# A change to a kernel

A Trainium2 kernel in raw Bass. Each change is traced through the code before it is run; then its result is given, and at the end why.

## The inputs

From the reference program:

~~~python
D_MODEL = 1024
BATCH = 1
SEQ = 2048
DEPTH = 1
DEC_BATCH = 8
DEC_SEQ = 1
PAST_LEN = 4096
PAGE_SIZE = 128
HEAD_DIM = 64
Q_BLOCK = 128
EPS = 1e-6
NEG_INF = -1e30
SCALE = HEAD_DIM ** -0.5
F32 = jnp.float32
A_WINDOWS = (128, 512, 2048)
A_DILATIONS = (1, 4, 16)
A_HPG = 2
A_HEADS = A_HPG * len(A_WINDOWS)
A_WIDTH = A_HEADS * HEAD_DIM
B_HEADS = 4
B_WIDTH = B_HEADS * HEAD_DIM
FGATE_BIAS0 = 8.0
C_HEADS = 6
C_INNER = C_HEADS * HEAD_DIM
C_GROUPS = 2
C_STATE = 128
C_CONV = 4
C_CONV_DIM = C_INNER + 2 * C_GROUPS * C_STATE
C_CHUNK = 128
MIX_WIDTH = A_WIDTH + B_WIDTH + C_INNER
D_FF = 2816
FFN_CONV = 3
REL_BUCKETS = 32
REL_MAX_DIST = 2048
IN_SIZES = (A_WIDTH, A_WIDTH, A_WIDTH, B_WIDTH, B_WIDTH, B_WIDTH, B_HEADS, C_INNER, C_CONV_DIM, C_HEADS)
IN_COLS = sum(IN_SIZES)
IN_SPLITS = tuple(int(s) for s in np.cumsum(IN_SIZES)[:-1])
kernel_name = "hybrid_dilated_fox_ssd_decoder_step"
~~~

The reference program's inputs, by name, type and shape:

~~~text
x_prompt: float32 [1, 2048, 1024]
x_sample: float32 [8, 1, 1024]
cache_win0: float32 [1, 8, 128, 2, 2, 64]
cache_win1: float32 [1, 8, 512, 2, 2, 64]
cache_win2: float32 [1, 8, 2048, 2, 2, 64]
cache_fox_kv: float32 [1, 320, 128, 2, 4, 64]
cache_fox_logf: float32 [1, 320, 128, 4]
state_ssm: float32 [1, 8, 6, 64, 128]
state_ssm_conv: float32 [1, 8, 3, 896]
state_ffn_conv: float32 [1, 8, 2, 2816]
page_table: int32 [8, 32]
rel_bias: float32 [32, 6]
ln_mix_w: float32 [1, 1024]
w_in: float32 [1, 1024, 3210]
fox_fgate_b: float32 [1, 4]
ssm_conv_w: float32 [1, 4, 896]
ssm_conv_b: float32 [1, 896]
ssm_dt_bias: float32 [1, 6]
ssm_A_log: float32 [1, 6]
ssm_D: float32 [1, 6]
ssm_norm_w: float32 [1, 384]
w_out: float32 [1, 1024, 1024]
ln_ffn_w: float32 [1, 1024]
w_up: float32 [1, 1024, 5632]
ffn_conv_w: float32 [1, 3, 2816]
ffn_conv_b: float32 [1, 2816]
w_down: float32 [1, 2816, 1024]
final_norm_w: float32 [1024]
~~~

## The kernel

This version passes the check below. Parts that the changes do not touch are left out, as marked.

~~~python
from contextlib import ExitStack, contextmanager
import numpy as np
import concourse.bass as bass
from concourse import mybir
F32 = mybir.dt.float32
F32R = mybir.dt.float32r
BF16 = mybir.dt.bfloat16
I32 = mybir.dt.int32
ALU = mybir.AluOpType
ACT = mybir.ActivationFunctionType
AX = mybir.AxisListType
P = 128
D_MODEL = 1024
KT = D_MODEL // P
SEQ = 2048
DEC = 8
TILES = SEQ // P
# ... lines 18 to 22 left out
EPS = 1e-6
# ... lines 24 to 38 left out
FF_TILES = D_FF // P
# ... lines 40 to 49 left out
    def __init__(self, sem):
        self.sem, self.base, self.n = sem, 0, 0
# ... lines 52 to 54 left out
    def link(self, eng, ins):
        self.mark(ins)
        eng.wait_ge(self.sem, self.base + self.n)
    @contextmanager
    def loop(self, i, trips, per_trip):
        base = self.base + self.n
        self.base, self.n = i * per_trip + base, 0
        yield
        assert self.n == per_trip, (self.n, per_trip)
        self.base, self.n = base + trips * per_trip, 0
def over_tiles(eng, body, steps=None, per_pair=0):
# ... lines 66 to 79 left out
    return bass.AP(tensor=ap_tensor, offset=offset, ap=[[0, parts]] + dims)
class Beside:
    def __init__(self, steps):
        self.steps = steps
        self.next_slot = next(steps, None)
# ... lines 85 to 88 left out
    H = B_HEADS
    QB = 512
    AUG = 4
    blocks = [(h, q) for h in range(H) for q in range(4)]
    NBLK = len(blocks)
    size = [4 * (q + 1) for _, q in blocks]
    first = [sum(size[:b]) for b in range(NBLK + 1)]
# ... lines 96 to 126 left out
    RING = 11
# ... lines 128 to 132 left out
        def sb(name, shape, dt=F32):
            return ctx.enter_context(nc.sbuf_tensor(f"fp_{name}", shape, dt))
        def ps(name, shape):
            return ctx.enter_context(nc.psum_tensor(f"fp_{name}", shape, F32))
        def sem(name):
            return ctx.enter_context(nc.semaphore(f"fp_{name}"))
# ... lines 139 to 160 left out
        index = sb("index", [P, 2], I32)
# ... lines 162 to 212 left out
        stored = [sem("stored0"), sem("stored1")]
# ... lines 214 to 370 left out
            def sums(a):
                b, x = divmod(a, 2)
                v.wait_ge(p_ready, a + 1)
                if x == 0:
                    if b:
                        v.wait_ge(o_done, b)
                    v.tensor_scalar(p_row[:], extra[0:DEC, 0], consts[0:DEC, IDENT, b:b + 1], None, ALU.mult
                                    ).then_inc(own_ready, 1)
                    dve.link(v, v.reduce_sum(den_dec[:, b], p_dec[:, 0], AX.X))
                    dve.link(v, v.tensor_tensor(den_dec[0:1, b], den_dec[0:1, b], extra[0:1, 0], ALU.add))
                else:
                    v.reduce_sum(den_part[:], p_dec[:, 1], AX.X)
                    dve.link(v, v.tensor_tensor(den_dec[:, b], den_dec[:, b], extra[:, 1], ALU.mult))
                    dve.link(v, v.tensor_tensor(den_dec[:, b], den_dec[:, b], den_part[:], ALU.add))
# ... lines 385 to 748 left out
    H = C_HEADS
    HG = H // C_GROUPS
    with ExitStack() as ctx:
        def sb(name, shape, dt=F32):
            return ctx.enter_context(nc.sbuf_tensor(name, shape, dt))
        def sem(name):
            return ctx.enter_context(nc.semaphore(name))
# ... lines 756 to 807 left out
        y_ps = x_ps
# ... lines 809 to 817 left out
        setup, gates_a, gates_mm, gates_tmp, gates_exp, diag_ready = (sem(f"sp_{n}") for n in (
            "setup", "gates_a", "gates_mm", "gates_tmp", "gates_exp", "diag_ready"))
        landed = [sem("sp_landed0"), sem("sp_landed1")]
        stored = [sem("sp_stored0"), sem("sp_stored1")]
# ... lines 822 to 1257 left out
            def convolve(c, half):
                if c == 0:
                    pe.wait_ge(diag_ready, 1)
                pe.wait_ge(in_ready, 2 * c + half + 1)
                pe.wait_ge(halo_ready, c + 1)
                if half and c >= 1:
                    pe.wait_ge(cb_ready, c)
                for k in range(*((4, CT) if half else (XT, 4))):
                    at = conv_ps[:, k * P:(k + 1) * P]
                    pe.matmul(at, diag[:, k, C_CONV], consts[:, ONES], start=True, stop=False)
                    for j in range(C_CONV):
                        last = pe.matmul(at, diag[:, k, j], xT[:, c % 2, k, j:j + P], start=False,
                                         stop=(j == C_CONV - 1))
                last.then_inc(conv_done, 1)
# ... lines 1272 to 1362 left out
def newton(v, dve, rstd, mean, root, tmp):
    dve.link(v, v.reciprocal(rstd, root))
    dve.link(v, v.tensor_tensor(tmp, rstd, rstd, ALU.mult))
    dve.link(v, v.tensor_tensor(tmp, tmp, mean, ALU.mult))
    dve.link(v, v.tensor_scalar(tmp, tmp, -0.5, 1.5, ALU.mult, ALU.add))
    return v.tensor_tensor(rstd, rstd, tmp, ALU.mult)
def over_pipeline(eng, body, steps=None, per=0):
# ... lines 1370 to 1381 left out
def out_project(nc, ma, mb, mc, x_d, w_d, consts_d, norm_w_d, lnw_d, x2_d, h2_d):
    H2 = 2 * GROUPS
    with ExitStack() as ctx:
        def sb(name, shape, dt=F32):
            return ctx.enter_context(nc.sbuf_tensor(f"op_{name}", shape, dt))
        def ps(name, shape):
            return ctx.enter_context(nc.psum_tensor(f"op_{name}_ps", shape, F32))
        def sem(name):
            return ctx.enter_context(nc.semaphore(f"op_{name}"))
# ... lines 1391 to 1400 left out
        part = sb("part", [P, ALL_TILES, 2])
# ... lines 1402 to 1411 left out
        x2 = sb("x2", [P, 2, D_MODEL])
        xn = sb("xn", [P, D_MODEL])
        h2 = sb("h2", [P, 2, KT, P])
        sq = sb("sq", [P, 2])
        root = sb("root", [P, 2])
        rstd = sb("rstd", [P, 2])
        tmp = sb("tmp", [P, 2])
# ... lines 1419 to 1421 left out
        setup, shares_exp, factors, c_mean, c_rooted = (sem(n) for n in (
            "setup", "shares_exp", "factors", "c_mean", "c_rooted"))
# ... lines 1424 to 1433 left out
        squared = sem("squared")
        mean_ready = sem("mean_ready")
        rooted = sem("rooted")
# ... lines 1437 to 1467 left out
            def body(t, slot, use, first, last):
                if not last:
                    sp.wait_ge(m_turned, t + 1)
                    load(t + 1, 1 - slot)
                    sp.wait_ge(x2_ready, t + 1)
                    load_x(t + 1, 1 - slot)
# ... lines 1474 to 1529 left out
            def body(t, slot, use, first, last):
                if not last:
                    split(t + 1, 1 - slot)
                if not first:
                    norm(t - 1, 1 - slot)
                    store(t - 1, 1 - slot)
# ... lines 1536 to 1543 left out
        def _(v):
# ... lines 1545 to 1578 left out
            def residual(t, slot):
# ... lines 1580 to 1589 left out
                v.wait_ge(mean_ready, t + 1)
                v.wait_ge(rooted, t + 2)
# ... lines 1592 to 1601 left out
            def body(t, slot, use, first, last):
                if not last:
                    split(t + 1, 1 - slot)
                if not first:
                    use_now[0] = use - 1 if slot == 0 else use
                    residual(t - 1, 1 - slot)
                    weigh(t - 1, 1 - slot)
# ... lines 1609 to 1613 left out
        def _(pe):
            pe.sem_inc(turned, 1)
            pe.sem_inc(mm_done, 1)
# ... lines 1617 to 1630 left out
            def body(t, slot, use, first, last):
# ... lines 1632 to 1634 left out
                if not first:
                    pe.wait_ge(x2_ready, t)
                if first:
# ... lines 1638 to 1640 left out
                for b, k in order:
                    cs = slice(b * 512, (b + 1) * 512)
                    if first and b == 0:
                        pe.wait_ge(w_ready, k + 1)
                    pe.matmul(acc_ps[:, slot, b], m_hi[:, slot, k], w_hi[:, k, cs], start=(k == 0), stop=False)
                    pe.matmul(acc_ps[:, slot, b], m_hi[:, slot, k], w_lo[:, k, cs], start=False, stop=False)
                    mm = pe.matmul(acc_ps[:, slot, b], m_lo[:, slot, k], w_hi[:, k, cs], start=False,
                                   stop=(k == KT - 1))
                mm.then_inc(mm_done, 1)
                if not first:
# ... lines 1651 to 1676 stand in the diff
        up_raw = sb("up_raw", [P, 2, KT, 2 * P])
        up_hi = sb("up_hi", [P, 2, KT, 2 * P], F32R)
        up_lo = sb("up_lo", [P, 2, KT, 2 * P], F32R)
        dn_raw = sb("dn_raw", [P, 2, D_MODEL])
        dn_hi = sb("dn_hi", [P, 2, D_MODEL], F32R)
        dn_lo = sb("dn_lo", [P, 2, D_MODEL], F32R)
        small = sb("small", [P, 2, FFN_CONV + 1 + HALO * DEC])
        gate = sb("gate", [P, 2, HALO + NT])
        conv = sb("conv", [P, W])
# ... lines 1686 to 1701 stand in the diff
        dn_landed = [sem(f"dn_landed{k}") for k in range(2)]
        up_hi_ready, up_ready = sem("up_hi_ready"), sem("up_ready")
        dn_hi_ready, dn_ready = sem("dn_hi_ready"), sem("dn_ready")
        gated = sem("gated")
        gate_ready = sem("gate_ready")
# ... lines 1707 to 1856 stand in the diff
                        dve.link(v, v.tensor_scalar(conv[:, ws:w], before[0], taps[0], tap_b, ALU.mult, ALU.add))
                    for k in range(1, FFN_CONV):
# ... lines 1859 to 1954 stand in the diff
        def sb(name, shape, dt=F32):
            return ctx.enter_context(nc.sbuf_tensor(f"dd_{name}", shape, dt))
        def ps(name, shape):
            return ctx.enter_context(nc.psum_tensor(f"dd_{name}_ps", shape, F32))
        def sem(name):
            return ctx.enter_context(nc.semaphore(f"dd_{name}"))
        ones = sb("ones", [P, P])
# ... lines 1962 to 1979 left out
        den_mm, weighed, o_mm, done, stored = (sem(n) for n in ("den_mm", "weighed", "o_mm", "done", "stored"))
# ... lines 1981 to 1983 left out
        def _(sp):
# ... lines 1985 to 1992 left out
            sp.wait_ge(done, 1)
            for g in range(GROUPS):
                sp.dma_start(ma[0:DEC, g * P:(g + 1) * P].rearrange("(a b) c -> a b c", a=1), row[:, g]
                             ).then_inc(stored, 16)
                sp.dma_start(ma[0:DEC, A_WIDTH + 4 * g:A_WIDTH + 4 * g + 4].rearrange("(a b) c -> a b c", a=1),
                             stat[:, g]).then_inc(stored, 16)
            sp.wait_ge(stored, 32 * GROUPS)
# ... lines 2000 to 2069 left out
def ssd_decode(nc, pb, consts_d, conv_rows_d, conv_state_d, heads_d, gates, state_d, bounce_d,
               s_ssm_d, s_conv_d, mc):
    H = C_HEADS
    XT = C_INNER // P
    NCV = C_CONV - 1
    with ExitStack() as ctx:
        def sb(name, shape, dt=F32):
            return ctx.enter_context(nc.sbuf_tensor(f"sd_{name}", shape, dt))
        def ps(name, shape):
            return ctx.enter_context(nc.psum_tensor(f"sd_{name}_ps", shape, F32))
        def sem(name):
            return ctx.enter_context(nc.semaphore(f"sd_{name}"))
# ... lines 2082 to 2086 left out
        conv = sb("conv", [DEC, CONV_DIM])
        tmp = sb("tmp", [DEC, CONV_DIM])
# ... lines 2089 to 2099 left out
        y_ps = ps("y", [P, 512])
        landed, a_ready, exp_done, conv_ready, tanh_ready, bounced, bc_landed, spread_ready = (sem(n) for n in (
            "landed", "a_ready", "exp_done", "conv_ready", "tanh_ready", "bounced", "bc_landed", "spread_ready"))
        turned, state_ready, yT_ready, y_turned, y_ready, squared, stored, out_done = (sem(n) for n in (
            "turned", "state_ready", "yT_ready", "y_turned", "y_ready", "squared", "stored", "out_done"))
# ... lines 2105 to 2210 left out
def project(nc, w_a, w_b, xT_d, lnw_d, pa, pb, gate_bias_d, gates, logf_p_d, logf_s_d, logf_stored, mixes,
            windows_s, windows_p, fox_s, fox_p, new_rows, caches, windows_out, state_ffn_d, s_ffn_old_d, copied):
    columns = [(w_a, pa, at, n) for at, n in A_BLOCKS] + [(w_b, pb, at, n) for at, n in B_BLOCKS]
    NB = len(columns)
# ... lines 2215 to 2219 left out
    steps = [(half, b, i) for half in range(2) for b in range(NB) for i in range(HALF + 1 - half)]
# ... lines 2221 to 2231 left out
        half, b, i = steps[n]
# ... lines 2233 to 2237 left out
    with ExitStack() as ctx:
        def sb(name, shape, dt=F32):
            return ctx.enter_context(nc.sbuf_tensor(f"pj_{name}", shape, dt))
        def sem(name):
            return ctx.enter_context(nc.semaphore(f"pj_{name}"))
        h_hi = sb("h_hi", [P, KT, HT], F32R)
        h_lo = sb("h_lo", [P, KT, HT], F32R)
# ... lines 2245 to 2250 left out
        sq = sb("sq", [P, KT, P])
# ... lines 2252 to 2254 left out
        root = sb("root", [P, ALL_TILES])
        rstd = sb("rstd", [P, ALL_TILES])
        tmp = sb("tmp", [P, 1])
# ... lines 2258 to 2271 left out
        hs_ready, h_hi_ready, h_ready = sem("hs_ready"), sem("h_hi_ready"), sem("h_ready")
        squared, added, summed, mean_ready, rooted, rstd_ready = (sem(n) for n in (
            "squared", "added", "summed", "mean_ready", "rooted", "rstd_ready"))
# ... lines 2275 to 2514 left out
        def _(pe):
# ... lines 2516 to 2521 left out
            for n in range(N):
# ... lines 2523 to 2525 left out
                if b == 0:
                    pe.wait_ge(h_ready, t + 1)
# ... lines 2528 to 2543 left out
def finish(nc, edge, p_ffn_d, copied, copied_count, new_rows, new_rows_count):
    with ExitStack() as ctx:
        stored = ctx.enter_context(nc.semaphore("fi_stored"))
        block = ctx.enter_context(nc.Block())
        @block.sync
        def _(sp):
            sp.dma_start(p_ffn_d, edge[:]).then_inc(stored, 16)
            sp.wait_ge(stored, 16)
# ... lines 2552 to 2559 left out
def program(nc, i, o):
    def scratch(name, shape):
        return nc.dram_tensor(name, shape, F32, kind="Internal").ap()
    T = ALL_TILES * P
    pa, pb = scratch("proj_a", [T, COLS_A]), scratch("proj_b", [T, COLS_B])
    ma, mb, mc = scratch("mix_a", [T, MIX_A]), scratch("mix_b", [T, B_WIDTH]), scratch("mix_c", [T, MIX_C])
    x2, h2 = scratch("x2", [T, D_MODEL]), scratch("h2", [ALL_TILES, P, KT, P])
# ... lines 2567 to 2569 left out
    with ExitStack() as ctx:
        copied = ctx.enter_context(nc.semaphore("copied"))
        new_rows = ctx.enter_context(nc.semaphore("new_rows"))
        logf_landed = ctx.enter_context(nc.semaphore("logf_landed"))
        logf_stored = ctx.enter_context(nc.semaphore("logf_stored"))
        kept = (copied, new_rows, logf_landed, logf_stored)
        gates = ctx.enter_context(nc.sbuf_tensor("gates", [P, ALL_TILES, B_HEADS + C_HEADS], F32))
        edge = ctx.enter_context(nc.sbuf_tensor("edge", [P, FF_TILES, FFN_CONV - 1], F32))
        project(nc, i["w_a"], i["w_b"], i["xT"], i["ln_mix"], pa, pb, i["gate_bias"], gates, o["p_logf"], o["s_logf"],
                logf_stored, (ma, mb, mc), wins_s, wins_p, o["s_fox"], o["p_fox"], new_rows,
                caches, wins_s, i["state_ffn"], o["s_ffn_old"], copied)
        fox_stage(nc, pa, i["consts"], gates, mb, i["table"], i["index"], i["fox_kv"], i["fox_logf"], o["s_logf"],
                  logf_landed, logf_stored)
        clear_semaphores(nc, kept)
        local_stage(nc, pa, pb, i["consts"], i["rel"], i["dist_prompt"], toep, i["conv_cols"], i["heads"],
                    gates, ma, mc, o["p_ssm"], o["p_conv"])
        dilated_decode(nc, pa, i["consts"], i["rel"], i["dist_sample"], caches, ma)
        ssd_decode(nc, pb, i["consts"], i["conv_rows"], i["state_conv"], i["heads"], gates, i["state"], bounce,
# ... lines 2588 to 2596 stand in the diff
    far = 16 + (np.log(np.maximum(dist, 1).astype(np.float32) / 16) / np.log(128.0).astype(np.float32) * 16
                ).astype(np.int32)
    return np.where(dist < 16, dist, np.minimum(far, BUCKETS - 1))
def constant_arrays():
    r = np.arange(P)
    k, n = r[:, None], r[None]
    squares = np.stack([k == n, k <= n, k > n, np.where(n > k, NEG, 0), np.ones((P, P)),
                        (k // PAGES == n // PAGES) & (k > n)]).astype(np.float32)
    prompt = np.zeros((BUCKETS + 1, GROUPS, 3 * P), np.float32)
    sample = np.zeros((BUCKETS, GROUPS + 1, P), np.float32)
    for g, d in enumerate(DILATIONS):
        for x in range(3 * P):
            steps = 2 * P - 1 - x
            if 0 <= steps <= P:
                prompt[bucket(steps * d), g, x] = 1
# ... lines 2612 to 2615 left out
    sample[0, GROUPS] = 1
# ... lines 2617 to 2625 left out
    squares, prompt, sample = constant_arrays()
    split = lambda w, n: w.reshape(n, P).T
    conv_rows = np.concatenate([a["ssm_conv_w"][0], a["ssm_conv_b"]], 0)
    small = np.concatenate([a["ffn_conv_w"][0].reshape(FFN_CONV, FF_TILES, P).transpose(1, 2, 0),
                            a["ffn_conv_b"][0].reshape(FF_TILES, P, 1),
                            a["state_ffn_conv"][0].reshape(DEC, FFN_CONV - 1, FF_TILES, P).transpose(2, 3, 1, 0)
                            .reshape(FF_TILES, P, -1)], 2)
# ... lines 2633 to 2684 left out
~~~

## The check

Each version is built for the chip and then run in the instruction-level simulator with its race detector on. The run must end, and the outputs must be finite and agree with the reference within bounds. A version can fail by a data race, a semaphore race, a deadlock, NaN or inf, wrong values, a read of memory that it has not written, or a refusal by the build. The simulator fills memory that was never written with NaN and refuses most reads of bytes that still belong to an earlier tile.

## Change 1, to the kernel above

~~~diff
--- before.py
+++ after.py
@@ -1651,26 +1651,41 @@
                     turn_out(t - 1)
             over_pipeline(pe, body)
             turn_out(16)
-def channel_mixer(nc, tag, sample, first_tile, h2_d, x2_d, w_up_d, w_down_d, small_d, final_w_d,
-                  edge, y_p_d, y_s_d, s_gate_d):
-    TT = TILES // 2
-    NT = TT * P + (DEC if sample else 0)
-    widths = [344] * 3 if sample else [512] * 2
-    nb = len(widths)
-    at = [sum(widths[:b]) for b in range(nb + 1)]
-    assert at[nb] == NT
-    YT = TT + (1 if sample else 0)
-    NA = YT * P
-    W = widths[0]
+class Half:
+    def __init__(self, sample, first_tile, prior):
+        self.tt = TILES // 2
+        self.sample = sample
+        self.nt = self.tt * P + (DEC if sample else 0)
+        self.widths = [344] * 3 if sample else [512] * 2
+        self.nb = len(self.widths)
+        self.at = [sum(self.widths[:b]) for b in range(self.nb + 1)]
+        assert self.at[self.nb] == self.nt
+        self.tiles = [(first_tile + i, i * P, P) for i in range(self.tt)] + ([(0, self.tt * P, DEC)] if sample else [])
+        self.yt = len(self.tiles)
+        blocks = prior.nb * FF_TILES if prior else 0
+        ahead = prior.nb - self.nb if prior else 0
+        self.blocks0 = blocks
+        self.one0, self.two0 = blocks + ahead, blocks + 2 * ahead
+        self.ff0 = FF_TILES if prior else 0
+        self.trip0 = FF_TILES // 2 if prior else 0
+        self.down0 = prior.yt * (FF_TILES // 2) if prior else 0
+        self.tile0 = prior.yt if prior else 0
+def channel_mixer(nc, h2_d, x2_d, w_up_d, w_down_d, small_d, final_w_d, edge, y_p_d, y_s_d, s_gate_d):
     HALO = FFN_CONV - 1
     TRIPS = FF_TILES // 2
+    RING = 3
+    first = Half(True, 1, None)
+    second = Half(False, 1 + TILES // 2, first)
+    halves = (first, second)
+    NT, YT, NB, W = first.nt, first.yt, first.nb, max(second.widths)
+    NA = YT * P
     with ExitStack() as ctx:
         def sb(name, shape, dt=F32):
-            return ctx.enter_context(nc.sbuf_tensor(f"{tag}_{name}", shape, dt))
+            return ctx.enter_context(nc.sbuf_tensor(f"cm_{name}", shape, dt))
         def ps(name, shape):
-            return ctx.enter_context(nc.psum_tensor(f"{tag}_{name}_ps", shape, F32))
+            return ctx.enter_context(nc.psum_tensor(f"cm_{name}_ps", shape, F32))
         def sem(name):
-            return ctx.enter_context(nc.semaphore(f"{tag}_{name}"))
+            return ctx.enter_context(nc.semaphore(f"cm_{name}"))
         h_hi = sb("h_hi", [P, KT, NT], F32R)
         h_lo = sb("h_lo", [P, KT, NT], F32R)
         y = sb("y", [P, YT, D_MODEL])
@@ -1686,16 +1701,19 @@
         a_hi = sb("a_hi", [P, 2, NA], F32R)
         a_lo = sb("a_lo", [P, 2, NA], F32R)
         s_gate = sb("s_gate", [P, FF_TILES, DEC])
-        sq = sb("sq", [P, YT])
+        final_w = sb("final_w", [P, D_MODEL])
+        sq = sb("sq", [P, 2, YT])
         root = sb("root", [P, YT])
         tmp = sb("tmp", [P, YT])
         rstd = sb("rstd", [P, YT])
-        g_ps = ps("g", [P, nb, 512])
-        u_ps = ps("u", [P, nb, 512])
+        g_ps = ps("g", [P, NB, 512])
+        u_ps = ps("u", [P, NB, 512])
         y_ps = ps("y", [P, 2, 512])
         setup = sem("setup")
-        y_landed = sem("y_landed")
         h_landed = [sem(f"h_landed{k}") for k in range(2)]
+        y_landed = [sem(f"y_landed{k}") for k in range(RING)]
+        stored = [sem(f"stored{k}") for k in range(RING)]
+        final_landed, gates_stored = sem("final_landed"), sem("gates_stored")
         h_hi_ready, h_ready = sem("h_hi_ready"), sem("h_ready")
         up_landed = [sem(f"up_landed{k}") for k in range(2)]
         small_landed = [sem(f"small_landed{k}") for k in range(2)]
@@ -1707,150 +1725,217 @@
         upped = sem("upped")
         conv_ready = sem("conv_ready")
         act_ready = sem("act_ready")
-        a_hi_ready, a_ready = sem("a_hi_ready"), sem("a_ready")
         prod_ready = sem("prod_ready")
         downed = sem("downed")
         added = sem("added")
-        squared, mean_ready, rooted, y_done, stored = (sem(n) for n in (
-            "squared", "mean_ready", "rooted", "y_done", "stored"))
+        squared, mean_ready, rooted, y_done = (sem(n) for n in ("squared", "mean_ready", "rooted", "y_done"))
         dve = Steps(sem("dve"))
         block = ctx.enter_context(nc.Block())
-        def sums(n):
-            return y_ps[:] if n % 2 == 0 else g_ps[:, 0:2]
         stage = y[:].rearrange("p t (k n) -> p t k n", k=KT)
-        tiles = [(first_tile + i, i * P, P) for i in range(TT)] + ([(0, TT * P, DEC)] if sample else [])
-        def over_trips(eng, body, steps=None, per=0):
-            with eng.Fori(0, TRIPS) as i:
-                if steps:
-                    with steps.loop(i, TRIPS, per):
-                        body(i)
-                else:
-                    body(i)
+        ring = dn_raw[:].rearrange("p s (k n) -> p s k n", k=KT)
+        def h_raw(m):
+            return stage[:, m] if m < YT else ring[:, (m - YT) % 2]
+        def h_count(m):
+            return m % 2, 16 * (m // 2 + 1)
+        def sums(H, n):
+            return y_ps[:] if (H.yt - 1 - n) % 2 == 0 else g_ps[:, 0:2]
+        norms = ([(0, YT)], [(0, 4), (4, 6), (6, 8)])
         @block.sync
         def _(sp):
-            def weights_up(i, s):
+            def load_h(m):
+                H = first if m < YT else second
+                k, count = h_count(m)
+                if m >= 2:
+                    sp.wait_ge(h_landed[k], count - 16)
+                if m in (YT, YT + 1):
+                    sp.wait_ge(dn_ready, FF_TILES + m - YT + 1)
+                elif m > YT:
+                    sp.wait_ge(h_ready, m - 1)
+                sp.dma_start(h_raw(m), h2_d[H.tiles[m - H.tile0][0]]).then_inc(h_landed[k], 16)
+            def load_x2(m):
+                H = first if m < YT else second
+                t = H.tiles[m - H.tile0][0]
+                if m < YT:
+                    sp.wait_ge(h_ready, m + 1)
+                if m >= RING:
+                    sp.wait_ge(y_landed[m % RING], 16 * (m // RING))
+                sp.dma_start(y[:, m - H.tile0], x2_d[t * P:(t + 1) * P, :]).then_inc(y_landed[m % RING], 16)
+            def store_y(m):
+                H = first if m < YT else second
+                t = H.tiles[m - H.tile0][0]
+                sp.wait_ge(y_done, m + 1)
+                if t == 0:
+                    sp.dma_start(y_s_d, y[0:DEC, m - H.tile0]).then_inc(stored[m % RING], 16)
+                else:
+                    sp.dma_start(y_p_d[(t - 1) * P:t * P, :], y[:, m - H.tile0]).then_inc(stored[m % RING], 16)
+            def load_up(H, i, s):
+                if not (H is first and isinstance(i, int) and i == 0):
+                    sp.wait_ge(up_ready, H.ff0 + i * 2 + s + 1)
                 sp.dma_start(up_raw[:, s], w_up_d[bass.ds(i * 2 + s, 1)].rearrange("a p k n -> (a p) k n")
                              ).then_inc(up_landed[s], 16)
-            def load_h(n):
-                sp.dma_start(stage[:, n], h2_d[tiles[n][0]]).then_inc(h_landed[n % 2], 16)
-            def load_x2(n):
-                t = tiles[n][0]
-                sp.dma_start(y[:, n], x2_d[t * P:(t + 1) * P, :]).then_inc(y_landed, 16)
-            for n in range(2):
-                load_h(n)
-            sp.dma_start(up_raw[:, 0], w_up_d[0]).then_inc(up_landed[0], 16)
-            sp.dma_start(up_raw[:, 1], w_up_d[1]).then_inc(up_landed[1], 16)
-            for n in range(2, len(tiles)):
-                sp.wait_ge(h_landed[n % 2], 16 * (n // 2))
-                load_h(n)
-            for n in range(len(tiles)):
-                sp.wait_ge(h_ready, n + 1)
-                load_x2(n)
-            def body(i):
-                for s in range(2):
-                    sp.wait_ge(conv_ready, (i * 2 + s + 1) * nb)
-                    sp.dma_start(small[:, s], small_d[bass.ds(i * 2 + s, 1)].rearrange("a p n -> (a p) n")
-                                 ).then_inc(small_landed[s], 16)
-                for s in range(2):
-                    sp.wait_ge(dn_ready, i * 2 + s + 1)
-                    sp.dma_start(dn_raw[:, s], w_down_d[bass.ds((i * 2 + s) * P, P), :]).then_inc(dn_landed[s], 16)
-            def ahead(i):
-                for s in range(2):
-                    sp.wait_ge(up_ready, i * 2 + s + 3)
-                    weights_up(i + 1, s)
+            def load_small(H, i, s):
+                sp.wait_ge(conv_ready, H.two0 + (i * 2 + s + 1) * H.nb)
+                sp.dma_start(small[:, s], small_d[bass.ds(i * 2 + s, 1)].rearrange("a p n -> (a p) n")
+                             ).then_inc(small_landed[s], 16)
+            def load_down(H, i, s):
+                if isinstance(i, int) and i == 0 and H is second:
+                    sp.wait_ge(h_ready, YT + second.yt - 1 + s)
+                elif not (isinstance(i, int) and i == 0):
+                    sp.wait_ge(dn_ready, H.ff0 + i * 2 + s + 1)
+                sp.dma_start(dn_raw[:, s], w_down_d[bass.ds((i * 2 + s) * P, P), :]).then_inc(dn_landed[s], 16)
+            def trip_ahead(H, i):
+                load_up(H, i + 1, 0), load_up(H, i + 1, 1)
+                load_small(H, i + 1, 0), load_small(H, i + 1, 1)
+                load_down(H, i + 1, 0), load_down(H, i + 1, 1)
+            load_h(0)
+            load_up(first, 0, 0)
+            load_h(1), load_h(2)
+            load_up(first, 0, 1)
+            load_small(first, 0, 0), load_small(first, 0, 1)
+            for m in range(3, YT):
+                load_h(m)
+            load_down(first, 0, 0), load_down(first, 0, 1)
+            for m in range(YT):
+                load_x2(m)
+            sp.dma_start(final_w[:], final_w_d.rearrange("(a n) -> a n", a=1).broadcast_to([P, D_MODEL])
+                         ).then_inc(final_landed, 16)
             with sp.Fori(0, TRIPS - 1) as i:
-                body(i)
-                ahead(i)
-            body(TRIPS - 1)
-            sp.wait_ge(dn_ready, FF_TILES + 1)
-            sp.dma_start(dn_raw[:, 0], final_w_d.rearrange("(a n) -> a n", a=1).broadcast_to([P, D_MODEL])
-                         ).then_inc(y_landed, 16)
+                trip_ahead(first, i)
+            load_up(second, 0, 0), load_up(second, 0, 1)
+            load_h(YT), load_h(YT + 1)
+            load_small(second, 0, 0), load_small(second, 0, 1)
+            for m in range(YT + 2, YT + second.yt):
+                load_h(m)
+            load_down(second, 0, 0), load_down(second, 0, 1)
+            load_up(second, 1, 0), load_up(second, 1, 1)
+            for m in range(RING):
+                store_y(m)
+            for m in range(YT):
+                sp.wait_ge(stored[m % RING], 16 * (m // RING + 1))
+                if m < second.yt:
+                    load_x2(YT + m)
+                if m + RING < YT:
+                    store_y(m + RING)
+            load_small(second, 1, 0), load_small(second, 1, 1)
+            load_down(second, 1, 0), load_down(second, 1, 1)
+            with sp.Fori(0, TRIPS - 2) as i:
+                trip_ahead(second, i + 1)
+            for m in range(YT, YT + second.yt):
+                store_y(m)
+            sp.dma_start(s_gate_d, s_gate[:]).then_inc(gates_stored, 16)
+            sp.wait_ge(gates_stored, 16)
+            for k in range(RING):
+                sp.wait_ge(stored[k], 16 * len(range(k, YT + second.yt, RING)))
         @block.gpsimd
         def _(pool):
-            pool.memset(a_hi[:, :, NT:].bitcast(F32), 0.0) if sample else None
-            pool.memset(a_lo[:, :, NT:].bitcast(F32), 0.0).then_inc(setup, 1) if sample else pool.sem_inc(setup, 1)
+            pool.memset(a_hi[:, :, NT:].bitcast(F32), 0.0)
+            pool.memset(a_lo[:, :, NT:].bitcast(F32), 0.0).then_inc(setup, 1)
             pool.sem_inc(up_ready, 2)
             pool.sem_inc(dn_ready, 2)
-            def body(i):
+            def trip(H, i):
                 for s in range(2):
-                    pool.wait_ge(up_hi_ready, i * 2 + s + 1)
-                    pool.wait_ge(upped, (i * 2 + s + 1) * nb)
+                    pool.wait_ge(up_hi_ready, H.ff0 + i * 2 + s + 1)
+                    pool.wait_ge(upped, H.two0 + (i * 2 + s + 1) * H.nb)
                     pool.tensor_tensor(up_lo[:, s], up_raw[:, s], up_hi[:, s].bitcast(F32), ALU.subtract
                                        ).then_inc(up_ready, 1)
                 for s in range(2):
-                    pool.wait_ge(dn_hi_ready, i * 2 + s + 1)
-                    pool.wait_ge(downed, i * YT + 1)
+                    pool.wait_ge(dn_hi_ready, H.ff0 + i * 2 + s + 1)
+                    pool.wait_ge(downed, H.down0 + i * H.yt + 1)
                     pool.tensor_tensor(dn_lo[:, s], dn_raw[:, s], dn_hi[:, s].bitcast(F32), ALU.subtract
                                        ).then_inc(dn_ready, 1)
-            over_trips(pool, body)
+            for H in halves:
+                with pool.Fori(0, TRIPS) as i:
+                    trip(H, i)
         @block.scalar
         def _(act):
-            for n, (t, c, w) in enumerate(tiles):
-                act.wait_ge(h_landed[n % 2], 16 * (n // 2 + 1))
-                act.activation(h_hi[:, :, c:c + w], stage[:, n, :, 0:w], ACT.Copy).then_inc(h_hi_ready, 1)
-            act.sem_inc(gate_ready, nb)
-            act.sem_inc(act_ready, 1)
-            def body(i):
+            def split_h(m):
+                H = first if m < YT else second
+                _, c, w = H.tiles[m - H.tile0]
+                k, count = h_count(m)
+                act.wait_ge(h_landed[k], count)
+                if H is second:
+                    act.wait_ge(upped, second.two0 + 2 * second.nb)
+                act.activation(h_hi[:, :, c:c + w], h_raw(m)[:, :, 0:w], ACT.Copy).then_inc(h_hi_ready, 1)
+            def split_up(H, i):
                 for s in range(2):
-                    act.wait_ge(up_landed[s], i * 16 + 16)
-                    act.wait_ge(upped, (i * 2 + s + 1) * nb)
+                    act.wait_ge(up_landed[s], (H.trip0 + i) * 16 + 16)
+                    act.wait_ge(upped, H.two0 + (i * 2 + s + 1) * H.nb)
                     act.activation(up_hi[:, s], up_raw[:, s], ACT.Copy).then_inc(up_hi_ready, 1)
+            def gates(H, i):
+                nb, at = H.nb, H.at
                 for s in range(2):
                     n0 = (i * 2 + s) * nb
                     for b in range(nb):
-                        act.wait_ge(gated, n0 + b + 1)
-                        act.wait_ge(prod_ready, n0 + nb)
-                        act.activation(gate[:, s, HALO + at[b]:HALO + at[b + 1]], g_ps[:, b, 0:widths[b]], ACT.Copy
+                        act.wait_ge(gated, H.blocks0 + n0 + b + 1)
+                        act.wait_ge(prod_ready, H.two0 + n0 + nb)
+                        act.activation(gate[:, s, HALO + at[b]:HALO + at[b + 1]], g_ps[:, b, 0:H.widths[b]], ACT.Copy
                                        ).then_inc(gate_ready, 1)
                     for b in range(nb):
-                        act.wait_ge(conv_ready, n0 + 2 * nb + b + 1)
-                        act.activation(gate[:, s, at[b]:at[b + 1]], conv[:, 0:widths[b]], ACT.Silu
+                        act.wait_ge(conv_ready, H.two0 + n0 + 2 * nb + b + 1)
+                        act.activation(gate[:, s, at[b]:at[b + 1]], conv[:, 0:H.widths[b]], ACT.Silu
                                        ).then_inc(act_ready, 1)
+            def split_down(H, i):
                 for s in range(2):
-                    act.wait_ge(dn_landed[s], i * 16 + 16)
-                    act.wait_ge(downed, i * YT + 1)
+                    act.wait_ge(dn_landed[s], (H.trip0 + i) * 16 + 16)
+                    act.wait_ge(downed, H.down0 + i * H.yt + 1)
                     act.activation(dn_hi[:, s], dn_raw[:, s], ACT.Copy).then_inc(dn_hi_ready, 1)
-            over_trips(act, body)
-            for n in range(YT):
-                act.wait_ge(added, (TRIPS - 1) * YT + n + 3)
-                act.activation(gate[:, 0, 0:D_MODEL], y[:, n], ACT.Square, accum_out=sq[:, n:n + 1]).then_inc(squared, 1)
-                act.wait_ge(squared, n + 1)
-            act.wait_ge(mean_ready, 1)
-            act.activation(root[:], sq[:], ACT.Sqrt).then_inc(rooted, 1)
-            for n, (t, c, w) in enumerate(tiles):
-                act.wait_ge(y_done, n + 1)
-                dst = y_s_d if t == 0 else y_p_d[(t - 1) * P:t * P, :]
-                act.dma_start(dst, y[0:w, n]).then_inc(stored, 16)
-            if sample:
-                act.dma_start(s_gate_d, s_gate[:]).then_inc(stored, 16)
-            act.wait_ge(stored, 16 * (YT + (1 if sample else 0)))
+            def squares(H):
+                for a, b in norms[halves.index(H)]:
+                    for n in range(a, b):
+                        act.wait_ge(added, H.down0 + (TRIPS - 1) * H.yt + n + 3)
+                        act.wait_ge(squared, H.tile0 + n)
+                        act.activation(gate[:, 0, HALO:HALO + D_MODEL], y[:, n], ACT.Square,
+                                       accum_out=sq[:, halves.index(H), n:n + 1]).then_inc(squared, 1)
+                    if H is second:
+                        act.wait_ge(mean_ready, 2 + norms[1].index((a, b)))
+                    else:
+                        act.wait_ge(mean_ready, 1)
+                    act.activation(root[:, a:b], sq[:, halves.index(H), a:b], ACT.Sqrt).then_inc(rooted, 1)
+            act.sem_inc(gate_ready, NB)
+            act.sem_inc(act_ready, 1)
+            split_h(0)
+            split_up(first, 0)
+            for m in range(1, YT):
+                split_h(m)
+            with act.Fori(0, TRIPS - 1) as i:
+                gates(first, i)
+                split_down(first, i)
+                split_up(first, i + 1)
+            gates(first, TRIPS - 1)
+            split_down(first, TRIPS - 1)
+            split_up(second, 0)
+            for m in range(YT, YT + second.yt):
+                split_h(m)
+            squares(first)
+            with act.Fori(0, TRIPS - 1) as i:
+                gates(second, i)
+                split_down(second, i)
+                split_up(second, i + 1)
+            gates(second, TRIPS - 1)
+            split_down(second, TRIPS - 1)
+            squares(second)
         @block.vector
         def _(v):
-            for n, (t, c, w) in enumerate(tiles):
-                v.wait_ge(h_hi_ready, n + 1)
-                v.tensor_tensor(h_lo[:, :, c:c + w], stage[:, n, :, 0:w], h_hi[:, :, c:c + w].bitcast(F32),
+            def finish_h(m):
+                H = first if m < YT else second
+                _, c, w = H.tiles[m - H.tile0]
+                v.wait_ge(h_hi_ready, m + 1)
+                v.tensor_tensor(h_lo[:, :, c:c + w], h_raw(m)[:, :, 0:w], h_hi[:, :, c:c + w].bitcast(F32),
                                 ALU.subtract).then_inc(h_ready, 1)
-            if sample:
-                v.memset(edge[:], 0.0).then_inc(setup, 1)
-            else:
-                v.sem_inc(setup, 1)
-            v.wait_ge(setup, 2)
-            v.sem_inc(prod_ready, 2 * nb)
-            v.sem_inc(conv_ready, 2 * nb)
-            v.sem_inc(added, 2)
-            def convolve(i, s):
+            def convolve(H, i, s):
+                nb, at = H.nb, H.at
                 n0 = (i * 2 + s) * nb
                 taps = [small[:, s, k:k + 1] for k in range(FFN_CONV)]
                 tap_b = small[:, s, FFN_CONV:FFN_CONV + 1]
                 before = [small[:, s, FFN_CONV + 1 + k * DEC:FFN_CONV + 1 + (k + 1) * DEC] for k in range(HALO)]
-                v.wait_ge(small_landed[s], i * 16 + 16)
-                v.wait_ge(prod_ready, n0 + nb)
+                v.wait_ge(small_landed[s], (H.trip0 + i) * 16 + 16)
+                v.wait_ge(prod_ready, H.two0 + n0 + nb)
                 dve.link(v, v.tensor_copy(gate[:, s, 0:HALO], edge[:, bass.ds(i * 2 + s, 1)].rearrange("p a n -> p (a n)")))
                 for b in range(nb):
-                    w = widths[b]
-                    ws = w - DEC if sample and b == nb - 1 else w
-                    v.wait_ge(gate_ready, n0 + nb + b + 1)
-                    v.wait_ge(act_ready, n0 + b + 1)
+                    w = H.widths[b]
+                    ws = w - DEC if H.sample and b == nb - 1 else w
+                    v.wait_ge(gate_ready, H.one0 + n0 + nb + b + 1)
+                    v.wait_ge(act_ready, H.blocks0 + n0 + b + 1)
                     dve.link(v, v.tensor_scalar(conv[:, 0:ws], gate[:, s, at[b]:at[b] + ws], taps[0], tap_b,
                                                 ALU.mult, ALU.add))
                     if ws != w:
@@ -1859,96 +1944,146 @@
                         last = v.scalar_tensor_tensor(out=conv[:, 0:ws], in0=gate[:, s, at[b] + k:at[b] + k + ws],
                                                       scalar=taps[k], in1=conv[:, 0:ws], op0=ALU.mult, op1=ALU.add)
                         if ws != w:
-                            src = before[k] if k < HALO else gate[:, s, HALO + NT - DEC:HALO + NT]
+                            src = before[k] if k < HALO else gate[:, s, HALO + H.nt - DEC:HALO + H.nt]
                             last = v.scalar_tensor_tensor(out=conv[:, ws:w], in0=src, scalar=taps[k],
                                                           in1=conv[:, ws:w], op0=ALU.mult, op1=ALU.add)
                         if k == 1 and b == nb - 1:
-                            end = at[nb] - (DEC if sample else 0)
+                            end = at[nb] - (DEC if H.sample else 0)
                             v.tensor_copy(edge[:, bass.ds(i * 2 + s, 1)].rearrange("p a n -> p (a n)"),
                                           gate[:, s, end:end + HALO])
-                            if sample:
+                            if H.sample:
                                 v.tensor_copy(s_gate[:, bass.ds(i * 2 + s, 1)].rearrange("p a n -> p (a n)"),
-                                              gate[:, s, HALO + NT - DEC:HALO + NT])
+                                              gate[:, s, HALO + H.nt - DEC:HALO + H.nt])
                         if k < FFN_CONV - 1:
                             dve.link(v, last)
                     last.then_inc(conv_ready, 1)
-            def multiply(i, s):
+            def multiply(H, i, s):
+                nb, at = H.nb, H.at
                 n0 = (i * 2 + s) * nb
                 for b in range(nb):
-                    w = widths[b]
-                    v.wait_ge(act_ready, n0 + b + 2)
-                    v.wait_ge(upped, n0 + 2 * nb + b + 1)
+                    w = H.widths[b]
+                    v.wait_ge(act_ready, H.blocks0 + n0 + b + 2)
+                    v.wait_ge(upped, H.two0 + n0 + 2 * nb + b + 1)
                     if b == 0:
-                        v.wait_ge(downed, i * YT + 1)
+                        v.wait_ge(downed, H.down0 + i * H.yt + 1)
                     cs = slice(at[b], at[b + 1])
                     g = gate[:, s, at[b]:at[b + 1]]
                     dve.link(v, v.tensor_tensor(g, g, u_ps[:, b, 0:w], ALU.mult))
                     dve.link(v, v.tensor_copy(a_hi[:, s, cs], g))
                     v.tensor_tensor(a_lo[:, s, cs], g, a_hi[:, s, cs].bitcast(F32), ALU.subtract
                                     ).then_inc(prod_ready, 1)
-            def body(i):
-                convolve(i, 0)
-                convolve(i, 1)
-                multiply(i, 0)
-                multiply(i, 1)
-                v.wait_ge(y_landed, 16 * YT)
-                for n in range(YT):
-                    v.wait_ge(downed, i * YT + n + 2)
-                    v.tensor_tensor(y[:, n], y[:, n], sums(n).rearrange("p a n -> p (a n)"), ALU.add
-                                    ).then_inc(added, 1)
-            over_trips(v, body, dve, 2 * (1 + nb * 4 + (1 if sample else 0)))
-            v.wait_ge(squared, YT)
-            dve.link(v, v.tensor_scalar(sq[:], sq[:], 1.0 / D_MODEL, EPS, ALU.mult, ALU.add))
-            v.sem_inc(mean_ready, 1)
-            v.wait_ge(rooted, 1)
-            dve.link(v, newton(v, dve, rstd[:], sq[:], root[:], tmp[:]))
-            v.wait_ge(y_landed, 16 * YT + 16)
+            def middle(H, i):
+                convolve(H, i, 0)
+                convolve(H, i, 1)
+                multiply(H, i, 0)
+                multiply(H, i, 1)
+            def add(H, i, n):
+                if isinstance(i, int) and i == 0:
+                    m = H.tile0 + n
+                    v.wait_ge(y_landed[m % RING], 16 * (m // RING + 1))
+                v.wait_ge(downed, H.down0 + i * H.yt + n + 2)
+                v.tensor_tensor(y[:, n], y[:, n], sums(H, n).rearrange("p a n -> p (a n)"), ALU.add).then_inc(added, 1)
+            def scale_of(H, part):
+                a, b = norms[halves.index(H)][part]
+                k = halves.index(H)
+                v.wait_ge(squared, H.tile0 + b)
+                dve.link(v, v.tensor_scalar(sq[:, k, a:b], sq[:, k, a:b], 1.0 / D_MODEL, EPS, ALU.mult, ALU.add))
+                v.sem_inc(mean_ready, 1)
+                v.wait_ge(rooted, k + part + 1)
+                dve.link(v, newton(v, dve, rstd[:, a:b], sq[:, k, a:b], root[:, a:b], tmp[:, a:b]))
+            def normed(n):
+                v.scalar_tensor_tensor(out=y[:, n], in0=y[:, n], scalar=rstd[:, n:n + 1], in1=final_w[:],
+                                       op0=ALU.mult, op1=ALU.mult).then_inc(y_done, 1)
+            def trip(H, i):
+                middle(H, i)
+                for n in range(H.yt):
+                    add(H, i, n)
+            for m in range(YT):
+                finish_h(m)
+            v.memset(edge[:], 0.0).then_inc(setup, 1)
+            v.wait_ge(setup, 2)
+            v.sem_inc(prod_ready, 2 * NB)
+            v.sem_inc(conv_ready, 2 * NB)
+            v.sem_inc(added, 2)
+            per = [2 * (1 + H.nb * 4 + (1 if H.sample else 0)) for H in halves]
+            trip(first, 0)
+            with v.Fori(0, TRIPS - 2) as i:
+                with dve.loop(i, TRIPS - 2, per[0]):
+                    trip(first, i + 1)
+            middle(first, TRIPS - 1)
             for n in range(YT):
-                v.scalar_tensor_tensor(out=y[:, n], in0=y[:, n], scalar=rstd[:, n:n + 1], in1=dn_raw[:, 0],
-                                       op0=ALU.mult, op1=ALU.mult).then_inc(y_done, 1)
+                add(first, TRIPS - 1, n)
+                if n > 0:
+                    finish_h(YT + n - 1)
+            v.wait_ge(final_landed, 16)
+            scale_of(first, 0)
+            for n in range(YT):
+                normed(n)
+            trip(second, 0)
+            with v.Fori(0, TRIPS - 2) as i:
+                with dve.loop(i, TRIPS - 2, per[1]):
+                    trip(second, i + 1)
+            middle(second, TRIPS - 1)
+            for n in range(5):
+                add(second, TRIPS - 1, n)
+            scale_of(second, 0)
+            normed(0)
+            add(second, TRIPS - 1, 5)
+            normed(1)
+            add(second, TRIPS - 1, 6)
+            normed(2), normed(3)
+            add(second, TRIPS - 1, 7)
+            scale_of(second, 1)
+            normed(4), normed(5)
+            scale_of(second, 2)
+            normed(6), normed(7)
         @block.tensor
         def _(pe):
-            pe.sem_inc(upped, 2 * nb)
+            pe.sem_inc(upped, 2 * NB)
             pe.sem_inc(downed, 1)
-            def project_up(i, s, half, ps_t, done):
+            def project_up(H, i, s, part, ps_t, done):
+                nb, at = H.nb, H.at
                 n0 = (i * 2 + s) * nb
                 for b in range(nb):
-                    if half == 0:
-                        pe.wait_ge(gate_ready, n0 + b + 1)
-                        pe.wait_ge(h_ready, sum(c < at[b + 1] for _, c, _ in tiles))
+                    if part == 0:
+                        pe.wait_ge(gate_ready, H.one0 + n0 + b + 1)
+                        pe.wait_ge(h_ready, H.tile0 + sum(c < at[b + 1] for _, c, _ in H.tiles))
                     else:
-                        pe.wait_ge(prod_ready, n0 + nb + b + 1)
+                        pe.wait_ge(prod_ready, H.two0 + n0 + nb + b + 1)
                     cs = slice(at[b], at[b + 1])
-                    out = ps_t[:, b, 0:widths[b]]
+                    out = ps_t[:, b, 0:H.widths[b]]
                     for k in range(KT):
-                        hi, lo = (w[:, s, k, half * P:(half + 1) * P] for w in (up_hi, up_lo))
+                        hi, lo = (w[:, s, k, part * P:(part + 1) * P] for w in (up_hi, up_lo))
                         pe.matmul(out, hi, h_hi[:, k, cs], start=(k == 0), stop=False)
                         pe.matmul(out, hi, h_lo[:, k, cs], start=False, stop=False)
                         last = pe.matmul(out, lo, h_hi[:, k, cs], start=False, stop=(k == KT - 1))
                     last.then_inc(done, 1)
-            def body(i):
-                pe.wait_ge(added, i * YT + 2)
+            def trip(H, i):
+                nb, at = H.nb, H.at
+                pe.wait_ge(added, H.down0 + i * H.yt + 1)
                 for s in range(2):
-                    pe.wait_ge(up_ready, i * 2 + s + 3)
-                    project_up(i, s, 0, g_ps, gated)
+                    pe.wait_ge(up_ready, H.ff0 + i * 2 + s + 3)
+                    project_up(H, i, s, 0, g_ps, gated)
                 for s in range(2):
-                    project_up(i, s, 1, u_ps, upped)
-                pe.wait_ge(dn_ready, i * 2 + 4)
-                pe.wait_ge(gate_ready, (i + 1) * 2 * nb + nb)
-                for n in range(YT):
-                    need = next(b for b in range(nb) if at[b + 1] >= min((n + 1) * P, NT)) + 1
-                    pe.wait_ge(prod_ready, (i * 2 + 1) * nb + 2 * nb + need)
-                    pe.wait_ge(added, i * YT + n + 1)
+                    project_up(H, i, s, 1, u_ps, upped)
+                pe.wait_ge(dn_ready, H.ff0 + i * 2 + 4)
+                pe.wait_ge(gate_ready, H.one0 + (i + 1) * 2 * nb + nb)
+                for n in range(H.yt):
+                    need = next(b for b in range(nb) if at[b + 1] >= min((n + 1) * P, H.nt)) + 1
+                    pe.wait_ge(prod_ready, H.two0 + (i * 2 + 1) * nb + 2 * nb + need)
+                    pe.wait_ge(added, H.down0 + i * H.yt + max(n + 1, 2))
+                    out = sums(H, n)
                     for b in range(2):
                         cs = slice(b * 512, (b + 1) * 512)
                         ts = slice(n * P, (n + 1) * P)
                         for k in range(2):
-                            pe.matmul(sums(n)[:, b], a_hi[:, k, ts], dn_hi[:, k, cs], start=(k == 0), stop=False)
-                            pe.matmul(sums(n)[:, b], a_hi[:, k, ts], dn_lo[:, k, cs], start=False, stop=False)
-                            last = pe.matmul(sums(n)[:, b], a_lo[:, k, ts], dn_hi[:, k, cs], start=False,
-                                             stop=(k == 1))
+                            pe.matmul(out[:, b], a_hi[:, k, ts], dn_hi[:, k, cs], start=(k == 0), stop=False)
+                            pe.matmul(out[:, b], a_hi[:, k, ts], dn_lo[:, k, cs], start=False, stop=False)
+                            last = pe.matmul(out[:, b], a_lo[:, k, ts], dn_hi[:, k, cs], start=False, stop=(k == 1))
                     last.then_inc(downed, 1)
-            over_trips(pe, body)
+            for H in halves:
+                with pe.Fori(0, TRIPS) as i:
+                    trip(H, i)
 def dilated_decode(nc, pa, consts_d, rel_d, onehot_d, caches, ma):
     NB2 = DEC * 2
     with ExitStack() as ctx:
@@ -2588,9 +2723,7 @@
                    o["s_ssm"], o["s_conv"], mc)
         clear_semaphores(nc, kept)
         out_project(nc, ma, mb, mc, i["x"], i["w_out"], i["consts"], i["norm_w"], i["ln_ffn"], x2, h2)
-        for half in range(2):
-            channel_mixer(nc, f"cm{half}", half == 0, 1 + half * (TILES // 2), h2, x2, i["w_up"], i["w_down"],
-                          i["ffn_small"], i["final_w"], edge, o["y_p"], o["y_s"], o["s_gate"])
+        channel_mixer(nc, h2, x2, i["w_up"], i["w_down"], i["ffn_small"], i["final_w"], edge, o["y_p"], o["y_s"], o["s_gate"])
         finish(nc, edge, o["p_edge"], copied, 16 * (2 + DEC // 4 + DEC), new_rows, 16 * (4 * GROUPS + 2))
 def bucket(dist):
     dist = np.asarray(dist)
~~~

### Trace

1. Hunks in order.
- Hunk 1: adds `Half` with count offsets, merges the two `channel_mixer` calls into one, `W = max(second.widths)` = 512, prefix `cm_`.
- Hunk 2: new `final_w`, `sq` of two rows, `g_ps`/`u_ps` with `NB` = 3 banks, and semaphores `y_landed[3]`, `stored[3]`, `final_landed`, `gates_stored`.
- Hunk 3: new queue programs for sync, gpsimd, scalar and vector. `h_raw` stages in `y` or `dn_raw`; `load_small`, `load_down`, `load_h` and `load_x2` are reordered.
- Hunk 4: `convolve`, `multiply`, `add`, norms and the tensor program, with offsets.
- Hunk 5: a single call in `program`.

2. Offsets. First: nb 3, nt 1032, yt 9, all offsets 0. Second: nb 2, yt 8, `blocks0` = 3·22 = 66, `ahead` = 1, `one0` = 67, `two0` = 68, `ff0` = 22, `trip0` = 11, `down0` = 99, `tile0` = 9. `upped` starts at 6 and gains 66, giving 72 = 68 + 2·2. `gate_ready` starts at 3 and ends at 69 = 67 + 2. `act_ready` gives 67 = 66 + 1, `downed` 100 = 99 + 1, `added` 101 = 99 + 2. `up_ready` and `dn_ready` end at 24 = 22 + 2. The bases agree.

3. Does SBUF still fit? Bytes per partition: `h_hi`, `h_lo` 66048; `y` 36864; up buffers 49152; dn buffers 24576; `small` 160; `gate` 8272; `conv` 2048; `a_hi`, `a_lo` 18432; `s_gate` 704; `final_w` 4096; `sq` 72; `root`, `tmp`, `rstd` 108; `gates` 680; `edge` 176. The sum is 211388. The Trainium skill's SBUF page leaves about 208 KiB, about 212,800 bytes, after the descriptor scratch, so about 1,400 remain. PSUM: 3 + 3 + 2 = 8 banks, which is exactly all of them.

4. Startup on sync, in queue order: `load_h(0)`, `load_up(first, 0, 0)`, `load_h(1), load_h(2)`, `load_up(first, 0, 1)`, `load_small(first, 0, 0), load_small(first, 0, 1)`, and only then `for m in range(3, YT): load_h(m)`. `load_up` has no wait for first at i = 0. `load_h(2)` waits `h_landed[0]` ≥ 16, which `load_h(0)` supplies.

5. What does `load_small(first, 0, 0)` wait for? The line is `sp.wait_ge(conv_ready, H.two0 + (i * 2 + s + 1) * H.nb)`, that is 0 + 1·3 = 3. With s = 1 it is 6. Unlike `load_up` and `load_down`, this helper has no exemption for i = 0. Sync therefore stops there until `conv_ready` is 3.

6. Who raises `conv_ready`? Two places, both on vector: `last.then_inc(conv_ready, 1)` inside `convolve`, and `v.sem_inc(conv_ready, 2 * NB)` = 6 at startup. The latter stands after `for m in range(YT): finish_h(m)`, after `v.memset(edge[:], 0.0)` and after `v.wait_ge(setup, 2)`. `convolve` stands later still.

7. Can vector get through nine `finish_h` calls while sync is stopped? `finish_h(m)` waits `h_hi_ready` ≥ m + 1. Scalar raises that once per `split_h(m)`.
- m = 0: `h_landed[0]` ≥ 16, supplied.
- `split_up(first, 0)`: `up_landed[0]`, `up_landed[1]` ≥ 16, both supplied before the stop; `upped` ≥ 3 and ≥ 6, met by `pe.sem_inc(upped, 2 * NB)`.
- m = 1: `h_landed[1]` ≥ 16, supplied by `load_h(1)`.
- m = 2: `h_landed[0]` ≥ 32, supplied by `load_h(2)`.
- m = 3: `h_count(3)` = (1, 32), so `h_landed[1]` ≥ 32. Only `load_h(1)` has raised it, to 16. The increment to 32 comes from `load_h(3)`, which sits behind `load_small` on sync.
So `h_hi_ready` stays at 3 and vector stays in `finish_h(3)` waiting for 4.

8. Could the `sem_inc` run before the vector waits? It is a sequencer instruction later in the same stream, and the wait in `finish_h(3)` stands before it. There is also `v.wait_ge(setup, 2)`: gpsimd gives one count, and vector's own memset, behind the same blocked wait, gives the other. Nothing lets the increment pass.

9. Other engines. Gpsimd does its memsets and `pool.sem_inc` calls, then `up_lo` for s = 0 and 1. For `dn_lo` it waits `dn_hi_ready` ≥ 1, which needs `load_down`, also behind the stop. Tensor starts with `pe.wait_ge(added, ... + 1)` = 1, and `added` is raised only after vector's startup loop. Neither touches `conv_ready` or `h_landed`. The cycle is sync → `conv_ready` → vector → `h_hi_ready` → scalar → `h_landed[1]` → sync.

10. The old order for comparison: all `load_h` preceded `body(i)`, which held the `conv_ready` wait, so vector's startup increment came within reach. The move of `load_small` ahead of `load_h(3)` creates the cycle.

11. Remaining places, briefly. `dn_raw` as the staging ring: `load_h(9)` waits `dn_ready` ≥ 23 and `load_h(10)` ≥ 24, the last `dn_lo` reads of first; `load_h(11)` waits `h_ready` ≥ 10, the reader of slot 0. `split_h` of second waits `upped` ≥ 72, so every first-half read of `h_hi` is over, and `finish_h` follows `h_hi_ready`. The write of `g_ps` in trip(second, 0) waits `added` ≥ 100, meaning 98 adds; with yt 9 the tile n = 7 is the last in `g_ps`, and it is the 98th. Tile n = 0 uses `y_ps` and waits `max(1, 2)`, so the 99th add is covered. The second half reverses parity, starting n = 0 in `g_ps`, for which `gate_ready` ≥ 67 + 4 + 2 = 73 covers its gate reads.

12. `squares` writes `gate[:, 0, 2:1026]`, inside 1034 columns; the last read by `multiply` precedes `added`, on which it waits. Reloads of `y` for second wait on `stored[m % RING]`, each with a single count in flight. These close.

13. Weighing: offsets, space and buffer reuse hold in the traced places. The cycle of steps 5 to 9 depends only on constants and queue order, so it is met on every schedule, before any trip of the mixer. The forecast is a hang at the mixer's startup, with sync waiting for `conv_ready` ≥ 3 while it is 0.

Verdict before the run: it deadlocks (chance of passing: 3 in 100).

### Result

The version deadlocked.

~~~text
DeadlockException: Deadlock detected!
simulate(): machine quiescent with 18 timeline(s) still parked — deadlock:
  core 0 I-20337: parked on SemWait { wait: SyncWait { sync_type: semaphore, id: 132, ant_name: Some("cm_conv_ready"), wait_mode: sem_ge_imm, wait_value: Some(3), wait_reg: None }, receive_overhead_ns: 0 }
  core 0 I-20714: parked on SemWait { wait: SyncWait { sync_type: semaphore, id: 154, ant_name: Some("cm_h_landed1"), wait_mode: sem_ge_imm, wait_value: Some(32), wait_reg: None }, receive_overhead_ns: 8 }
  core 0 I-21089: parked on SemWait { wait: SyncWait { sync_type: semaphore, id: 145, ant_name: Some("cm_h_hi_ready"), wait_mode: sem_ge_imm, wait_value: Some(4), wait_reg: None }, receive_overhead_ns: 7 }
[cut]
~~~

## Trying a fix

Steps 5 to 7 of the trace found it: the first parked instruction is sync in load_small (cm_conv_ready, 3), the second scalar in split_h(3) (cm_h_landed1, 32), the third vector in finish_h(3) (cm_h_hi_ready, 4). The message's list is cut there.

~~~diff
--- before.py
+++ after.py
@@ -1775,5 +1775,6 @@
                              ).then_inc(up_landed[s], 16)
             def load_small(H, i, s):
-                sp.wait_ge(conv_ready, H.two0 + (i * 2 + s + 1) * H.nb)
+                if not (H is first and isinstance(i, int) and i == 0):
+                    sp.wait_ge(conv_ready, H.two0 + (i * 2 + s + 1) * H.nb)
                 sp.dma_start(small[:, s], small_d[bass.ds(i * 2 + s, 1)].rearrange("a p n -> (a p) n")
                              ).then_inc(small_landed[s], 16)
~~~

The first two loads of small have no earlier reader, so they need no wait; load_h(3) then follows and the startup cycle opens. Counts, slots and the SBUF total stay unchanged, and later small loads keep their waits, including second at 70 and 72. The risk is a fault further on that the hang hid; the recounted handover through dn_raw, the norms and the y reloads closes, so a pass is likely. Chance of passing: 88 in 100.

The patched version passed the check.

The run confirms that skipping the startup wait ends the hang and that the rest of the merged mixer passes in the simulator; the patched version was not run on a chip. The patch cures the fault and adds no order. It gives up no part of the change: the early place of the `small` loads stays. `load_up` and `load_down` already exempt the first trip, so no other place needs mending.

## Why change 1 failed

The deciding rule comes from the code: each engine runs its stream in order, and a wait whose only increment lies behind itself through other engines never ends. The old mixer issued every `load_h` before its first `conv_ready` wait.

Nothing in the mixer has read `small` before these two loads, so the wait guarded no earlier access there. A chip would hang as well, because the cycle follows from queue order and constants alone (not run).

The trace in hindsight. Steps 5 to 7 decided it, and they hold. Off the cause, step 11 says, after the second half's first write of `g_ps`, "Tile n = 0 uses `y_ps` and waits `max(1, 2)`, so the 99th add is covered". In the second half n = 0 gives (8 − 1 − 0) % 2 = 1, which is `g_ps`, as that step's next sentence says; `y_ps` is first written by n = 1, whose wait is `added` ≥ 99 + 2 = 101, meaning 99 adds. The conclusion holds. The byte sum 211388 and the offsets recount correctly. The patched version differs only in the skipped wait, so its pass also bears out, in the simulator, the space, ring and reload findings of steps 3, 11 and 12; that says nothing of a chip.

To carry over. When loads are moved earlier in an issuing queue, check each buffer-free wait at its first use: find where its starting increment stands and whether the engine that gives it needs, directly or through other engines, a load still behind the wait.
